# A change to a kernel

A Trainium2 kernel in raw Bass for eight cores. Each change is traced through the code before it is run; then its result is given, and at the end why.

## The inputs

From the reference program:

~~~python
D_MODEL = 1024
BATCH = 8
SEQ = 2048
DEPTH = 1
DEC_BATCH = 128
DEC_SEQ = 1
GLA_HEADS = 4
GLA_DK = 64
GLA_DV = 128
GLA_QK = GLA_HEADS * GLA_DK
GLA_V = GLA_HEADS * GLA_DV
GLA_RANK = 16
GLA_GATE_TEMP = 16.0
SSD_HEADS = 8
SSD_HEADDIM = 64
SSD_INNER = SSD_HEADS * SSD_HEADDIM
SSD_GROUPS = 2
SSD_STATE = 64
CONV_W = 4
SSD_CONV_DIM = SSD_INNER + 2 * SSD_GROUPS * SSD_STATE
CHUNK = 64
EPS = 1e-6
PROJ_SIZES = (GLA_QK, GLA_QK, GLA_V, GLA_V, GLA_RANK, SSD_INNER, SSD_CONV_DIM, SSD_HEADS, D_MODEL, D_MODEL)
IN_DIM = sum(PROJ_SIZES)
def setup_inputs(seed: int = 0) -> dict:
    key = jax.random.key(seed)
    ks = jax.random.split(key, 20)
    f = jnp.float32
    def nrm(k, shape, s):
        return jax.random.normal(k, shape, f) * s
    dt0 = jnp.exp(jax.random.uniform(ks[12], (DEPTH, SSD_HEADS), f, math.log(1e-3), math.log(1e-1)))
    return {
        'x_prompt': nrm(ks[0], (BATCH, SEQ, D_MODEL), 1.0),
        'x_sample': nrm(ks[1], (DEC_BATCH, DEC_SEQ, D_MODEL), 1.0),
        'state_gla': nrm(ks[2], (DEPTH, DEC_BATCH, GLA_HEADS, GLA_DK, GLA_DV), 1.0),
        'state_ssm': nrm(ks[3], (DEPTH, DEC_BATCH, SSD_HEADS, SSD_HEADDIM, SSD_STATE), 0.5),
        'state_conv': nrm(ks[4], (DEPTH, DEC_BATCH, CONV_W - 1, SSD_CONV_DIM), 1.0),
        'norm_g': 1.0 + nrm(ks[5], (DEPTH, D_MODEL), 0.02),
        'w_in': nrm(ks[6], (DEPTH, D_MODEL, IN_DIM), D_MODEL ** -0.5),
        'w_a2': nrm(ks[7], (DEPTH, GLA_RANK, GLA_QK), GLA_RANK ** -0.5),
        'b_a2': nrm(ks[8], (DEPTH, GLA_QK), 0.1),
        'gla_norm_g': 1.0 + nrm(ks[9], (DEPTH, GLA_V), 0.02),
        'conv_w': nrm(ks[10], (DEPTH, CONV_W, SSD_CONV_DIM), CONV_W ** -0.5),
        'conv_b': nrm(ks[11], (DEPTH, SSD_CONV_DIM), 0.01),
        'dt_bias': dt0 + jnp.log(-jnp.expm1(-dt0)),
        'a_log': jnp.log(jax.random.uniform(ks[13], (DEPTH, SSD_HEADS), f, 1.0, 16.0)),
        'd_skip': 1.0 + nrm(ks[14], (DEPTH, SSD_HEADS), 0.1),
        'ssd_norm_g': 1.0 + nrm(ks[15], (DEPTH, SSD_INNER), 0.02),
        'w_br_gla': nrm(ks[16], (DEPTH, GLA_V, D_MODEL), GLA_V ** -0.5),
        'w_br_ssd': nrm(ks[17], (DEPTH, SSD_INNER, D_MODEL), SSD_INNER ** -0.5),
        'w_out': nrm(ks[18], (DEPTH, D_MODEL, D_MODEL), D_MODEL ** -0.5),
        'final_norm_g': 1.0 + nrm(ks[19], (D_MODEL,), 0.02),
    }
~~~

## The kernel

This version passes the check below. Parts that the changes do not touch are left out, as marked.

~~~python
import numpy as np
from contextlib import ExitStack
from itertools import product
import concourse.bass as bass
import concourse.mybir as mybir
from concourse.bass_utils import run_bass_kernel_spmd
F32 = mybir.dt.float32
BF16 = mybir.dt.bfloat16
AF = mybir.ActivationFunctionType
ALU = mybir.AluOpType
AX = mybir.AxisListType
D = 1024
T = 2048
# ... lines 14 to 17 left out
SC = 256
NSC = T // SC
NCH = T // 128
class Sig:
    def __init__(self, sem, keys, step=1):
        self.sem = sem
        self.step = step
        self.count = {k: step * (i + 1) for i, k in enumerate(keys)}
        self.made = 0
    def at(self, *key):
        return self.sem, self.count[key]
    def up(self, *key):
        self.made += self.step
        assert self.count[key] == self.made, (key, self.made)
        return self.sem, self.step
def bc_rows(ap1d, nparts, n, off=0):
    return bass.AP(ap1d.tensor, off, [[0, nparts], [1, n]])
def dap(t, off, pat):
    return bass.AP(t.tensor, off, pat)
def v4(ap, h):
    return ap.rearrange("p (h i) -> p h i", h=h)
SAMPLE_F = {(0, 1): ("qk", "ad"), (0, 2): ("v", "g", "aT"), (0, 3): ("a2", "xc", "buf"), (0, 4): ("z", "u0"), (0, 5): ("u1",),
            (4, 1): ("o",), (7, 1): ("ga0",), (7, 2): ("brg0", "ssum"), (7, 3): ("ga1",), (7, 4): ("brg1",),
            (8, 0): ("gb1",), (8, 1): ("brs1",), (8, 4): ("out0", "out1")}
SAMPLE_T = {(0, 0): ("xnT",), (4, 5): ("ogT",), (7, 6): ("yT",), (8, 3): ("mT",)}
def ring_orders():
    f, c_, t_ = [], [], []
    def conv(s, cc):
        if s < NSC and cc % 2 == 0:
            f.append(("cv", s, cc))
    t_ += [("x", 0), ("x", 1)]
    for cc in range(6):
        conv(0, cc)
# ... lines 51 to 62 stand in the diff
            f += [("out", p - 2, 0, 0), ("out", p - 2, 0, 1)]
        if p == NSC:
            f += [("s", "gb0"), ("s", "brs0")]
        if p + 1 < NSC:
            t_.append(("x", 2 * p + 3))
        if p < NSC:
            c_ += [("cum", 2 * p), ("bcu0", 2 * p), ("bcu1", 2 * p)]
            f += [("kq", p, i) for i in range(4)]
        if 2 <= p:
            f += [("out", p - 2, 1, 0), ("out", p - 2, 1, 1)]
        if p < NSC:
            c_ += [("cum", 2 * p + 1), ("bcu0", 2 * p + 1), ("bcu1", 2 * p + 1)]
        for i in range(8):
            c = 2 * p + i // 4
            if p < NSC:
                if i % 4 == 0:
                    c_ += [("bx", c), ("sc", c), ("a", c, "c")]
                    t_.append(("kb", c))
                    if i:
                        t_.append(("yg", c - 1))
                    f += [("v", c), ("g", c)]
                elif i % 4 == 1:
                    c_ += [("o", c), ("kv", c)]
                    f.append(("z", c))
                elif i % 4 == 2:
                    c_ += [("y", c), ("h", c)]
                else:
                    t_.append(("og", c))
            if 1 <= p <= NSC:
                f += [("gate", p - 1, i), ("br", p - 1, i)]
# ... lines 93 to 95 left out
            t_ += [("s", n) for n in SAMPLE_T.get((p, i), ())]
    return f, c_, t_
RING_F, RING_C, RING_T = ring_orders()
def build_program():
# ... lines 100 to 120 left out
    with ExitStack() as st:
        def sb(name, shape, dt):
            return st.enter_context(nc.sbuf_tensor(name, shape, dt))
# ... lines 124 to 143 left out
        pt = st.enter_context(nc.psum_tensor("pt", [128, 1024], BF16))
# ... lines 145 to 186 left out
        yg = sb("yg", [128, 512], BF16)
        sqj = sb("sqj", [128, 512], BF16)
        ogT = sb("ogT", [128, 2, 4, SC], BF16)
# ... lines 190 to 192 left out
        diffs = [v4(yx[:, :], 4), tg[:, :, :].rearrange("p a (b c) -> p (a b) c", c=128)]
# ... lines 194 to 198 left out
        SS, CC, TT, two = range(NSC), range(NCH), range(NCH), range(2)
# ... lines 200 to 214 left out
        d_xt = [sig("d_xt%d" % i, range(i, NCH, 2), step=16) for i in two]
        xsq = sig("xsq", TT)
        rstd1 = sig("rstd1", keys=[(t, n) for t in range(4) for n in ("ln", "exp")])
        rstd3 = sig("rstd3", keys=[(t, n) for t in range(4, NCH) for n in ("mean", "pow")])
# ... lines 219 to 250 left out
        ogt = sig("ogt", CC); ogc = sig("ogc", CC); ygt = sig("ygt", CC); ygc = sig("ygc", CC)
        d_xr = [sig("d_xr%d" % i, SS, step=16) for i in two]
        gam = sig("gam", SS, range(8)); brm = sig("brm", SS, range(8))
# ... lines 254 to 262 left out
        p_pe = sig("p_pe", keys=[(n,) for n in ["xnT", "qk", "ad", "v", "g", "aT", "a2", "xc", "buf", "z", "u0", "u1", "xcA", "xcB", "o", "ogT",
# ... lines 264 to 270 left out
        p_dve = sig("p_dve", keys=[("xnT",), ("a",), ("dt",), ("a2",), ("buf",)] + [("cv", w, cc) for w in range(4) for cc in range(6)] + [("dA",)]
                    + [k for j in range(8) for k in [("Gu", j)] + [("Gr", j, r) for r in range(4)]]
                    + [("xdt",), ("Hu", 0), ("Hr", 0), ("Hu", 1), ("Hr", 1), ("og",), ("Hu", 2), ("Hr", 2), ("ogT",)]
# ... lines 274 to 280 left out
        e_vgz = {n: sig("e_" + n, range(1), step=16) for n in ("v", "g", "z", "u", "dt", "dA", "ba", "a", "buf")}
# ... lines 282 to 304 left out
        for c in CC:
# ... lines 306 to 319 left out
            freed[("og", c)] = ogc.at(c)
            freed[("yg", c)] = ygc.at(c)
        for n in ("qk", "v", "g", "z", "u0", "u1", "aT", "xcA", "xcB", "o"):
            freed[("s", n)] = p_act.at(n)
        for n in ("xnT", "a2", "buf", "ogT", "ssum", "mT", "out0", "out1"):
# ... lines 325 to 333 left out
        bank_of, before = {}, {}
        for order, ring in ((RING_F, banks[0:3]), (RING_C, banks[3:7]), (RING_T, [pt])):
# ... lines 336 to 354 left out
        ogT_f = ogT[:, 1, :, :].rearrange("p a b -> p (a b)").bitcast(F32)
# ... lines 356 to 373 left out
        cst1 = ogT[0:3, 0, :, :].rearrange("p a b -> p (a b)").bitcast(F32)
# ... lines 375 to 384 left out
        def tensor_program(e):
# ... lines 386 to 401 left out
            def proj_tok(out, c, c0, n):
                if c == 0:
                    weight(c0, c0 + n)
                sl = slice((c % 2) * 128, (c % 2) * 128 + 128)
                for kc in range(8):
                    i = mm(out, xnT[c // 2 % 3][:, kc, sl], w_in_bf[:, kc, c0:c0 + n], kc == 0, kc == 7)
# ... lines 408 to 414 left out
            def conv_proj(s, c0):
                b = v4(take("cv", s, c0)[:, :], 2)
# ... lines 417 to 429 left out
            def cumulate(c):
# ... lines 431 to 434 left out
                for g in range(2):
                    b = v4(take("bcu%d" % g, c)[:, :], 4)
# ... lines 437 to 449 left out
            def sample(p, i):
# ... lines 451 to 470 left out
                elif (p, i) == (0, 3):
# ... lines 472 to 480 left out
                    e.wait_ge(*e_vgz["buf"].at(0))
# ... lines 482 to 495 left out
                elif (p, i) == (4, 5):
                    b = take("s", "ogT")
                    e.wait_ge(*p_dve.at("og"))
                    e.transpose(b[:, 0:64], ogs[0:64, :], ident_bf[0:64, 0:64]).then_inc(*p_pe.up("ogT"))
                elif p == 7 and i in (1, 3):
                    s_proj("ga%d" % (i // 2), C_GA + i // 2 * 512, 512)
                elif p == 7 and i in (2, 4):
                    e.wait_ge(*p_dve.at("ogT"))
# ... lines 504 to 510 left out
                    b = take("s", "yT")
                    e.wait_ge(*p_dve.at("yn1"))
                    e.transpose(b[:, 0:128], ynd[:, :], ident_bf[:, :]).then_inc(*p_pe.up("yT"))
                elif (p, i) == (8, 0):
                    s_proj("gb1", C_GB + 512, 512)
                elif (p, i) == (8, 1):
                    s_branch("brs1", ynT3, wbrs, 1)
                elif (p, i) == (8, 3):
                    b = take("s", "mT")[:, 0:8 * NS].rearrange("p (kc t) -> p kc t", kc=8)
                    e.wait_ge(*p_pool.at("mrg1"))
                    for kc in range(8):
                        ins = e.transpose(b[:, kc, :], xm[:, kc * 128:(kc + 1) * 128], ident_bf[0:NS, 0:NS])
                    ins.then_inc(*p_pe.up("mT"))
                elif (p, i) == (8, 4):
                    e.wait_ge(*p_dve.at("mT"))
                    for half in range(2):
                        b = take("s", "out%d" % half)
                        for kc in range(8):
                            ins = mm(b[0:NS, :], mTs[:, kc, :], wout[:, kc, half * 512:(half + 1) * 512], kc == 0, kc == 7)
                        ins.then_inc(*p_pe.up("out%d" % half))
            def ssd_transpose(c):
                b = take("yg", c)
                e.wait_ge(*ygd.at(c))
                for cc in range(4):
                    i = e.transpose(b[:, cc * 128:(cc + 1) * 128], yg[:, cc * 128:(cc + 1) * 128], ident_bf[:])
                i.then_inc(*ygt.up(c))
            def x_phase(p):
                if p < NSC:
                    proj(take("a", p)[0:16, 0:SC], p, C_A, 16).then_inc(*amm_.up(p))
                    bdt = take("dt", p)[:, 0:16].rearrange("p (t h) -> p t h", t=2)
# ... lines 541 to 546 stand in the diff
                    for cc in range(4):
                        i = e.transpose(b[0:NS, cc * 128:(cc + 1) * 128], xcT[:, cc, :], ident_f[:, :])
                    i.then_inc(*p_pe.up("xcA"))
                    b = take("s", "xcB")
                    for cc in (4, 5):
                        i = e.transpose(b[0:NS, (cc - 4) * 128:(cc - 3) * 128], xcT[:, cc, :], ident_f[:, :])
                    i.then_inc(*p_pe.up("xcB"))
                if p + 1 < NSC:
                    norm_transpose(2 * p + 2)
                if p < NSC:
                    if p == 0:
                        e.wait_ge(*d_wa2.at(0))
                    bv = v4(take("w2", p)[:, :], 2)
                    e.wait_ge(*alrc.at(p))
                    for cc in range(2):
                        i = mm(bv[:, cc, :], wa2[:, cc * 128:(cc + 1) * 128], alr[:, :], True, True)
# ... lines 563 to 570 stand in the diff
                    s_branch("brs0", ynT3, wbrs, 0)
                if p + 1 < NSC:
                    norm_transpose(2 * p + 3)
                if p < NSC:
                    cumulate(2 * p)
                    for i in range(4):
                        b = take("kq", p, i)
                        proj(b[:, 0:SC], p, (C_K, C_Q)[i // 2] + (i % 2) * 128, 128).then_inc(*kqm.up(p, i))
                if 2 <= p:
                    out_proj(p - 2, 1)
                if p < NSC:
                    cumulate(2 * p + 1)
            def recur_a(c):
                s, sl = c // 2, slice((c % 2) * 128, (c % 2) * 128 + 128)
                b = take("bx", c)
                e.wait_ge(*csil.at(s, 6))
                for cc in range(4):
                    i = e.transpose(b[:, cc * 128:(cc + 1) * 128], xsT[s % 2][:, cc, sl], ident_f[:])
                i.then_inc(*bxt.up(c))
                b = take("sc", c)[:, 0:256].rearrange("p (g i) -> p g i", g=2)
                mm(b, BT[s % 2][:, sl], Cpad[s % 2][:, :, sl], True, True).then_inc(*scmm.up(c))
                proj_tok(take("v", c)[:, :], c, C_V, 512).then_inc(*vmm.up(c))
                b = v4(take("a", c, "c")[:, :], 4)
                e.wait_ge(*kqd.at(s, 3))
                for cc in range(2):
                    i = mm(b[:, 2 * cc:2 * cc + 2, :], ktT[:, cc, sl], qpad[:, 2 * cc:2 * cc + 2, sl], True, True)
                i.then_inc(*amm.up(c))
                b = take("kb", c)
                for cc in range(2):
                    e.transpose(b[:, cc * 128:(cc + 1) * 128], ktT[:, cc, sl], ident_bf[:])
                e.transpose(b[:, 256:384], BT[s % 2][:, sl], ident_bf[:]).then_inc(*kbt.up(c))
                proj_tok(take("g", c)[:, :], c, C_G, 512).then_inc(*gmm.up(c))
            def recur_o(c):
                sl = slice((c % 2) * 128, (c % 2) * 128 + 128)
                b = v4(take("o", c)[:, :], 4)
# ... lines 606 to 609 left out
                for h in range(4):
                    mm(b[:, h, :], ATm[:, h, :], vtok[:, h * 128:(h + 1) * 128], True, False)
                    i = mm(b[:, h, :], qpad[:, h, sl], S_bf[:, h // 2, :], False, True)
# ... lines 613 to 636 left out
            def gate_and_branch(s, m):
                ms = slice(m * 128, (m + 1) * 128)
                b = v4(take("gate", s, m)[:, :], 2)
# ... lines 640 to 642 left out
                b = v4(take("br", s, m)[:, :], 2)
                if m == 0:
                    if s == 0:
                        e.wait_ge(*fold.at("s", 3))
                    e.wait_ge(*ogc.at(2 * s + 1))
                    e.wait_ge(*ygc.at(2 * s + 1))
                for i, (w, src) in enumerate(((wbrg, ogT), (wbrs, ygT))):
                    for cc in range(4):
                        ins = mm(b[:, i, :], w[:, cc, ms], src[:, s % 2, cc, :], cc == 0, cc == 3)
                ins.then_inc(*brm.up(s, m))
            def y_phase(p):
                for i in range(8):
# ... lines 655 to 664 left out
                    if p < NSC and i % 4 == 3:
# ... lines 666 to 669 left out
                        ins.then_inc(*ogt.up(c))
                    if i in (0, 2, 4) and p + 1 < NSC:
                        conv_proj(p + 1, i)
                    if p < NSC and i == 4:
                        ssd_transpose(c - 1)
# ... lines 675 to 690 left out
            e.wait_ge(*hup.at(NCH - 1, "add"))
# ... lines 692 to 699 left out
                i = mm(banks[5][0:4, (cc - 4) * 128:(cc - 3) * 128], xbc_raw[:, cc, 0:4], ident_f[:], True, True)
            i.then_inc(*stt_pe.up("c1"))
            x_phase(NSC)
            y_phase(NSC)
            x_phase(NSC + 1)
        def scalar_program(e):
            def act(out, in_, func, **kw):
                return e.activation(out=out, in_=in_, func=func, **kw)
            def copy(out, in_):
                return e.activation(out=out, in_=in_, func=AF.Identity)
            def norm_square(t):
                e.wait_ge(*d_xt[t % 2].at(t))
                if t > 1:
                    e.wait_ge(*xtr.at(t - 2))
                for k in pieces(t // 2 - 2):
                    if t % 2 == 0 and k[1] % 3 == 1:
                        e.wait_ge(*s_st[1].at(*k))
                        e.wait_ge(*piece_read(k))
                if t % 2 and t > 1:
                    e.wait_ge(*csil.at(t // 2 - 1, 6))
                act(xnb[t % 2][:, :], xb[t % 2][:], AF.Square, accum_out=ss[:, t % 2:t % 2 + 1]).then_inc(*xsq.up(t))
            def norm_scale(t):
                e.wait_ge(*(rstd1.at(t, "exp") if t < 4 else rstd3.at(t, "pow")))
                act(xnb[t % 2][:, :], xb[t % 2][:], AF.Identity, scale=sm[:, t % 2:t % 2 + 1]).then_inc(*xns.up(t))
            def normalise(t):
                r = sm[:, t % 2:t % 2 + 1]
                norm_square(t)
                e.wait_ge(*xsq.at(t))
                act(r, ss[:, t % 2:t % 2 + 1], AF.Ln, scale=1.0 / D, bias=EPS).then_inc(*rstd1.up(t, "ln"))
# ... lines 729 to 734 stand in the diff
            def conv_copy(s, c0):
                e.wait_ge(*cvm.at(s, c0))
                if s and c0 == 0:
                    e.wait_ge(*carry.at(s - 1))
                copy(xbc_raw[:, c0:c0 + 2, 3:SC + 3], v4(bank_of[("cv", s, c0)][:, :], 2)).then_inc(*xbcc.up(s, c0))
            def conv_base(s, c0):
                if c0:
                    e.wait_ge(*csil.at(s, c0 - 1))
                else:
                    if s:
                        e.wait_ge(*csil.at(s - 1, 6))
                    e.wait_ge(*xtr.at(2 * s + 1))
                for cc in (c0, c0 + 1):
                    act(cacc[cc % 2][:, :], v4(bank_of[("cv", s, c0)][:, :], 2)[:, cc % 2, :], AF.Identity, scale=cw(3, cc), bias=cb[:, cc:cc + 1]).then_inc(*cvb.up(s, cc))
            def conv_silu(s, cc):
                pb = s % 2
                e.wait_ge(*conv.at(s, cc, 2))
                if cc < 4:
                    act(xsT[pb][:, cc, :], cacc[cc % 2][:, :], AF.Silu).then_inc(*csil.up(s, cc))
                elif cc == 4:
                    act(BT[pb][:, :], cacc[0][:, :], AF.Silu).then_inc(*csil.up(s, 4))
                else:
                    for g in range(2):
                        pr = slice(64 * g, 64 * g + 64)
                        act(Cpad[pb][pr, g, :], cacc[1][pr, :], AF.Silu).then_inc(*csil.up(s, 5 + g))
            def decays(c):
                for g in range(2):
                    pr = slice(64 * g, 64 * g + 64)
                    bv = v4(bank_of[("bcu%d" % g, c)][:, :], 4)
                    e.wait_ge(*dif.at(c, g))
                    if c > 1 and g == 0:
                        e.wait_ge(*ymm.at(c - 2))
                    act(decay[:, c % 2, 4 * g:4 * g + 4, :], diffs[g], AF.Exp).then_inc(*dec.up(c, g))
                    if c > 1 and g == 0:
                        e.wait_ge(*hup.at(c - 2, "mul"))
                    act(ecum[c % 2][pr, :, :], bv[pr, :, :], AF.Exp).then_inc(*ecu.up(c, g))
            def final_square(s, ti):
                e.wait_ge(*res.at(s, ti, 1))
                if s:
                    e.wait_ge(*rstd2.at(s - 1, ti, "mean"))
                act(mrgT[:, :, ti * 128:(ti + 1) * 128], xb[ti][:].rearrange("p (a b) -> p a b", a=8), AF.Square,
                    accum_out=ss[:, 14 + ti:15 + ti]).then_inc(*fsq.up(s, ti))
            def x_phase(p):
# ... lines 778 to 783 stand in the diff
                    e.wait_ge(*e_vgz["g"].at(0))
                    e.wait_ge(*e_vgz["z"].at(0))
                    s_copy(xcs[:, 0:512], "xcA")
                    s_copy(xcs[:, 512:768], "xcB")
                if p < NSC:
                    e.wait_ge(*dtr.at(p))
                    act(dtt[:, :, :], dtt[:, :, :], AF.Exp).then_inc(*dtx.up(p, "e"))
                    if p == 1:
                        e.wait_ge(*p_dve.at("dt"))
                        act(sm[0:NS, 24:32], sm[0:NS, 24:32], AF.Exp).then_inc(*p_act.up("dte"))
                    bv = v4(bank_of[("w2", p)][:, :], 2)
                    e.wait_ge(*w2m.at(p))
                    if p:
                        e.wait_ge(*kqd.at(p - 1, 3))
                        e.wait_ge(*eblc.at(p - 1))
                    else:
                        e.wait_ge(*k_prm.at("nba2"))
                    if p == 1:
                        e.wait_ge(*e_vgz["u"].at(0))
                    for k in pieces(p - 1):
                        if k[1] % 3 % 2 == 0:
                            e.wait_ge(*s_st[0].at(*k))
                            e.wait_ge(*piece_read(k))
                    for cc in range(2):
                        act(eb[:, cc, :], bv[:, cc, :], AF.Exp, scale=-1.0, bias=nba2[:, cc:cc + 1]).then_inc(*ebx.up(p, "e%d" % cc))
                    if p == 1:
                        e.wait_ge(*p_dve.at("a2"))
                        act(a_s, a_s, AF.Exp, scale=-1.0).then_inc(*p_act.up("ae"))
                    e.wait_ge(*dtx.at(p, "e"))
                    act(dtt[:, :, :], dtt[:, :, :], AF.Ln, bias=1.0).then_inc(*dtx.up(p, "ln"))
                    if p == 1:
                        e.wait_ge(*p_act.at("dte"))
                        act(sm[0:NS, 24:32], sm[0:NS, 24:32], AF.Ln, bias=1.0).then_inc(*p_act.up("dtl"))
                    e.wait_ge(*ebx.at(p, "e1"))
                    act(eb[:, :, :], eb[:, :, :], AF.Ln, bias=1.0).then_inc(*ebx.up(p, "ln"))
# ... lines 819 to 826 stand in the diff
                    e.wait_ge(*ebe.at(p))
                    act(enb[:, :, :], bpos[:, :, :], AF.Exp, scale=1.0 / 16).then_inc(*enbe.up(p))
                    if p == 1:
                        e.wait_ge(*p_dve.at("dA"))
                        act(sm[0:NS, 32:40], sm[0:NS, 32:40], AF.Exp).then_inc(*p_act.up("dA"))
                        e.wait_ge(*p_act.at("al"))
                        act(a_s, a_s, AF.Exp, scale=-1.0 / 16).then_inc(*p_act.up("aa"))
                    decays(2 * p)
                if 2 <= p:
                    final_square(p - 2, 0)
                if p < NSC:
                    decays(2 * p + 1)
                if p == NSC:
                    s_tanh(gbS[0], "gb0", "thb0")
                if 2 <= p:
                    final_square(p - 2, 1)
                if p == 0:
                    e.wait_ge(*e_x.at(0))
                    act(xn_s, x_s, AF.Square, accum_out=ss[0:NS, 2:3]).then_inc(*p_act.up("sqx"))
                    e.wait_ge(*p_act.at("sqx"))
                    act(sm[0:NS, 2:3], ss[0:NS, 2:3], AF.Ln, scale=1.0 / D, bias=EPS).then_inc(*p_act.up("lnx"))
                    e.wait_ge(*p_act.at("lnx"))
                    act(sm[0:NS, 2:3], sm[0:NS, 2:3], AF.Exp, scale=-0.5).then_inc(*p_act.up("rx"))
                    e.wait_ge(*p_act.at("rx"))
                    act(xn_s, x_s, AF.Identity, scale=sm[0:NS, 2:3]).then_inc(*p_act.up("xn"))
            def s_copy(dst, name):
                e.wait_ge(*p_pe.at(name))
                copy(dst, bank_of[("s", name)][0:NS, 0:dst.shape[1]]).then_inc(*p_act.up(name))
            def s_tanh(dst, name, key):
                e.wait_ge(*p_pe.at(name))
                act(dst, bank_of[("s", name)][0:NS, :], AF.Tanh, scale=0.5).then_inc(*p_act.up(key))
            def sample(p, i):
# ... lines 859 to 864 left out
                elif (p, i) == (0, 2):
# ... lines 866 to 868 left out
                    copy(alr[0:16, 0:NS], bank_of[("s", "aT")][0:16, 0:NS]).then_inc(*p_act.up("aT"))
                elif (p, i) == (0, 3):
                    e.wait_ge(*p_pe.at("xc"))
                    copy(xcT, bank_of[("s", "xc")][:, 0:6 * NS].rearrange("p (c s) -> p c s", c=6)).then_inc(*p_act.up("xcp"))
# ... lines 873 to 900 left out
                elif (p, i) == (8, 0):
                    e.wait_ge(*ogd.at(NCH - 1))
                    e.wait_ge(*yzd.at(NCH - 1))
# ... lines 904 to 907 left out
            def gate_tanh(p, i):
# ... lines 909 to 913 left out
                act(tg[:, :, :], v4(bank_of[("gate", p - 1, i)][:, :], 2), AF.Tanh, scale=0.5).then_inc(*gth.up(p - 1, i))
            def y_phase(p):
                for i in range(8):
                    c = 2 * p + i // 4
                    sl = slice((c % 2) * 128, (c % 2) * 128 + 128)
                    chunk, gates = p < NSC, 1 <= p <= NSC
                    if chunk and i % 4 == 0:
                        e.wait_ge(*kbt.at(c))
                        if c:
                            e.wait_ge(*kvm.at(c - 1))
                        copy(kpad_diag, pt[:, 0:256].rearrange("p (c h d) -> p c h d", c=2, h=2)).then_inc(*kcp.up(c))
                        if c:
                            e.wait_ge(*hmm.at(c - 1))
                        copy(Bpad_diag, pt[:, 256:384].rearrange("p (g n) -> p g n", g=2)).then_inc(*bcp.up(c))
                        e.wait_ge(*vmm.at(c))
                        copy(vtok[:, :], bank_of[("v", c)][:, :]).then_inc(*vcp.up(c))
                        e.wait_ge(*gmm.at(c))
                        if c:
                            e.wait_ge(*ogd.at(c - 1))
                        act(gt[:, :], bank_of[("g", c)][:, :], AF.Silu).then_inc(*gsil.up(c))
                    if chunk and i % 4 == 1:
                        b = bank_of[("o", c)]
                        e.wait_ge(*omm.at(c))
                        if c:
                            e.wait_ge(*orst.at(c - 1, "mean"))
                        for h in range(4):
                            ins = act(sqj[:, h * 128:(h + 1) * 128], b[:, h * 128:(h + 1) * 128], AF.Square, accum_out=ss[:, 8 + h:9 + h])
                        ins.then_inc(*osq.up(c))
                        e.wait_ge(*zmm.at(c))
                        if c:
                            e.wait_ge(*yzd.at(c - 1))
                        act(zt[:, :], bank_of[("z", c)][:, :], AF.Silu).then_inc(*zsil.up(c))
# ... lines 946 to 951 stand in the diff
                        norm_scale(2 * p + 4)
                    if i in (0, 2, 4) and p + 1 < NSC:
                        conv_copy(p + 1, i)
                        conv_base(p + 1, i)
                    if chunk and i == 4:
                        ssd_copy(c - 1)
                    if chunk and i % 4 == 1:
                        e.wait_ge(*sup.at(c, "mul"))
                        copy(S_bf[:, :, :], S_f[:, :, :]).then_inc(*scp.up(c))
                    if chunk and i % 4 == 2:
                        e.wait_ge(*yzd.at(c))
                        if c:
                            e.wait_ge(*yrst.at(c - 1, "mean"))
                        for g in range(2):
                            ins = act(sqj[:, g * 256:(g + 1) * 256], yx[:, g * 256:(g + 1) * 256], AF.Square, accum_out=ss[:, 12 + g:13 + g])
                        ins.then_inc(*ysq.up(c))
# ... lines 968 to 980 stand in the diff
            e.wait_ge(*k_rep.at("A"))
            act(A_rep[:], A_rep[:], AF.Exp).then_inc(*k_expA.up(0))
            e.wait_ge(*k_zero.at("Bpad"))
            e.wait_ge(*k_prm.at("prm"))
            normalise(2)
            for c0 in (0, 2, 4):
                conv_copy(0, c0)
                if c0:
                    conv_silu(0, c0 - 2)
                    conv_silu(0, c0 - 1)
                conv_base(0, c0)
            conv_silu(0, 4)
            conv_silu(0, 5)
            normalise(3)
            for p in range(NSC):
                x_phase(p)
                y_phase(p)
            x_phase(NSC)
            y_phase(NSC)
            x_phase(NSC + 1)
        def vector_program(e):
            def tt(out, in0, in1, op):
                return e.tensor_tensor(out=out, in0=in0, in1=in1, op=op)
            def ts(out, in0, s1, s2, op0, op1=None):
                if op1 is None:
                    return e.tensor_scalar(out=out, in0=in0, scalar1=s1, scalar2=None, op0=op0)
                return e.tensor_scalar(out=out, in0=in0, scalar1=s1, scalar2=s2, op0=op0, op1=op1)
            def stt(out, in0, scalar, in1, op0, op1):
                return e.scalar_tensor_tensor(out=out, in0=in0, scalar=scalar, in1=in1, op0=op0, op1=op1)
            def norm_evacuate(t):
# ... lines 1011 to 1014 left out
                tt(xnT[s % 3][:, :, (t % 2) * 128:(t % 2) * 128 + 128], pt[:, :].rearrange("p (kc t) -> p kc t", kc=8),
# ... lines 1016 to 1033 left out
            def final_scale(s, ti):
                e.wait_ge(*rstd2.at(s, ti, "pow"))
                if s == 0 and ti == 0:
                    e.wait_ge(*d_fng.at(0))
                stt(xb[ti][:], xb[ti][:], sm[:, 40 + ti:41 + ti], fng_rep[:], ALU.mult, ALU.mult).then_inc(*fin.up(s, ti))
            def differences(c):
# ... lines 1040 to 1046 left out
                for g in range(2):
                    bv = v4(bank_of[("bcu%d" % g, c)][:, :], 4)
                    e.wait_ge(*bcu.at(c, g))
                    if g and c == 2:
                        e.wait_ge(*e_vgz["v"].at(0))
# ... lines 1052 to 1058 left out
            def x_phase(p):
# ... lines 1060 to 1065 left out
                if p < NSC:
# ... lines 1067 to 1074 left out
                    for cc in range(2):
                        for ci in range(2):
                            sl = slice(ci * 128, (ci + 1) * 128)
                            i = e.tensor_tensor_scan(out=bpos[:, cc, sl], data0=ones_f[:, :], data1=eb[:, cc, sl], initial=0.0,
                                                     op0=ALU.mult, op1=ALU.add)
                    i.then_inc(*scan.up(p))
                if 2 <= p:
                    residual(p - 2, 0)
                if p + 1 < NSC:
                    norm_evacuate(2 * p + 3)
                if p < NSC:
                    differences(2 * p)
                    e.wait_ge(*enbe.at(p))
                    for cc in range(2):
                        e.wait_ge(*kqm.at(p, cc))
                        tt(ktT[:, cc, :], bank_of[("kq", p, cc)][:, 0:SC], enb[:, cc, :], ALU.mult).then_inc(*kqd.up(p, cc))
                    for cc in range(2):
                        e.wait_ge(*kqm.at(p, 2 + cc))
                        for hh in range(2):
                            pr = slice(64 * hh, 64 * hh + 64)
                            i = stt(qpad[pr, 2 * cc + hh, :], bank_of[("kq", p, 2 + cc)][pr, 0:SC], 0.125, eb[pr, cc, :], ALU.mult, ALU.mult)
                        i.then_inc(*kqd.up(p, 2 + cc))
                if 2 <= p:
                    residual(p - 2, 1)
                if p < NSC:
                    differences(2 * p + 1)
                if p == NSC + 1:
                    e.wait_ge(*p_pool.at("fr"))
                    stt(xs2, xs2, sm[0:NS, 2:3], fng_rep[0:NS, :], ALU.mult, ALU.mult).then_inc(*p_dve.up("fin"))
                if p == NSC:
# ... lines 1105 to 1111 stand in the diff
            def s_gate(key, gate, tanh, name):
                e.wait_ge(*p_act.at(tanh))
                e.wait_ge(*p_pe.at(name))
                stt(gate, gate, 1.0, bank_of[("s", name)][0:NS, :], ALU.add, ALU.mult).then_inc(*p_dve.up(key))
            def update_gla(k):
                j, S = k[1], piece[k[1] % 3 % 2]
                e.wait_ge(*s_ld[j % 3 % 2].at(*k))
                e.wait_ge(*p_pool.at("kv", j))
                for r in range(4):
                    rs = slice(r * 128, (r + 1) * 128)
                    i = stt(S[:, rs], S[:, rs], a1[:, 4 * j + r:4 * j + r + 1], prod[:, rs], ALU.mult, ALU.add)
                i.then_inc(*p_dve.up("Gu", j))
            def accumulate_gla(k):
                j, S = k[1], piece[k[1] % 3 % 2]
                e.wait_ge(*p_dve.at("Gu", j))
                for r in range(4):
                    rs, q = slice(r * 128, (r + 1) * 128), q1[:, 4 * j + r:4 * j + r + 1]
                    if (j, r) == (0, 0):
                        ts(pacc, S[:, rs], q, None, ALU.mult).then_inc(*p_dve.up("Gr", 0, 0))
                    else:
                        e.wait_ge(*(p_dve.at("Gr", j, r - 1) if r else p_dve.at("Gr", j - 1, 3)))
                        stt(pacc, S[:, rs], q, pacc, ALU.mult, ALU.add).then_inc(*p_dve.up("Gr", j, r))
            def update_ssd(k):
                j, H = k[1], piece[k[1] % 3 % 2]
                e.wait_ge(*s_ld[j % 3 % 2].at(*k))
                e.wait_ge(*p_pool.at("xB", j))
                stt(H, H, dtA2[:, 1:2], prod, ALU.mult, ALU.add).then_inc(*p_dve.up("Hu", j))
            def reduce_ssd(k):
                j = k[1]
                e.wait_ge(*p_pool.at("HC", j))
                e.tensor_reduce(out=y2s[:, j * 8:j * 8 + 8], in_=prod.rearrange("p (q n) -> p q n", q=8), axis=AX.X, op=ALU.add).then_inc(*p_dve.up("Hr", j))
            def sample(p, i):
# ... lines 1144 to 1154 left out
                if (p, i) == (0, 0):
                    e.wait_ge(*p_pe.at("xnT"))
                    tt(xnTs, pt[:, 0:8 * NS].rearrange("p (kc t) -> p kc t", kc=8), ng.unsqueeze(2).broadcast_to([128, 8, NS]), ALU.mult).then_inc(*p_dve.up("xnT"))
# ... lines 1158 to 1162 left out
                elif (p, i) == (0, 3):
                    e.wait_ge(*p_pe.at("a2"))
                    e.wait_ge(*e_vgz["ba"].at(0))
# ... lines 1166 to 1185 left out
                elif (p, i) == (4, 6):
                    e.wait_ge(*p_pe.at("ogT"))
                    e.tensor_copy(out=ogTs, in_=pt[:, 0:64].rearrange("p (s h) -> p h s", h=4)).then_inc(*p_dve.up("ogT"))
# ... lines 1189 to 1211 left out
                elif (p, i) == (7, 7):
                    e.wait_ge(*p_pe.at("yT"))
                    for j in range(2):
                        pr = slice(64 * j, 64 * j + 64)
                        e.tensor_copy(out=ynT3[pr, :, :].rearrange("p (g h) s -> p g h s", g=2),
                                      in_=pt[pr, 0:128].rearrange("p (h j s g) -> p j g h s", h=2, j=2, g=2)[:, j]).then_inc(*p_dve.up("yT%d" % j))
                elif (p, i) == (8, 1):
                    s_gate("gb1", gbS[1], "thb1", "brs1")
                elif (p, i) == (8, 3):
                    e.wait_ge(*p_pe.at("mT"))
                    e.tensor_copy(out=mTs, in_=pt[:, 0:8 * NS].rearrange("p (kc t) -> p kc t", kc=8)).then_inc(*p_dve.up("mT"))
# ... lines 1223 to 1228 left out
            def gate_mul(p, i):
                e.wait_ge(*gth.at(p - 1, i))
                e.wait_ge(*brm.at(p - 1, i))
                stt(tg[:, :, :], tg[:, :, :], 1.0, v4(bank_of[("br", p - 1, i)][:, :], 2), ALU.add, ALU.mult).then_inc(*gmul.up(p - 1, i))
            def y_phase(p):
                for i in range(8):
                    c = 2 * p + i // 4
                    if p < NSC:
                        s, ci = p, c % 2
                        sl = slice(ci * 128, (ci + 1) * 128)
                        dc = decay[:, ci, :, :]
                        if i % 4 == 0:
# ... lines 1241 to 1254 left out
                            tt(ATm[:, :, :], v4(bank_of[("a", c, "c")][:, :], 4),
                               mask_bf[:, :].unsqueeze(1).broadcast_to([128, 4, 128]), ALU.mult).then_inc(*amd.up(c))
                            e.wait_ge(*ecu.at(c, 1))
                            for g in range(2):
                                pr = slice(64 * g, 64 * g + 64)
                                ins = tt(CsT[pr, :, :], ecum[ci][pr, :, :], Cpad[s % 2][pr, g, sl].unsqueeze(1).broadcast_to([64, 4, 128]), ALU.mult)
# ... lines 1261 to 1279 left out
                        elif i % 4 == 2:
                            b = bank_of[("o", c)]
                            e.wait_ge(*orst.at(c, "pow"))
                            e.wait_ge(*gsil.at(c))
                            if c:
                                e.wait_ge(*ogt.at(c - 1))
                            for h in range(4):
                                hs = slice(h * 128, (h + 1) * 128)
                                ins = stt(og[:, hs], b[:, hs], sm[:, 8 + h:9 + h], gt[:, hs], ALU.mult, ALU.mult)
                            ins.then_inc(*ogd.up(c))
                            e.wait_ge(*ymm.at(c))
                            e.wait_ge(*xdd.at(c, 1))
                            tt(yx[:, :], bank_of[("y", c)][:, :], yx[:, :], ALU.add).then_inc(*yxd.up(c))
                            if c:
                                e.wait_ge(*hcp.at(c - 1))
                                e.wait_ge(*hup.at(c - 1, "add"))
                            tt(hT_f[:, :, :], hT_f[:, :, :], ecum[ci][:, :, 127:128].broadcast_to([128, 4, 64]), ALU.mult).then_inc(*hup.up(c, "mul"))
                            e.wait_ge(*yxd.at(c))
                            e.wait_ge(*zsil.at(c))
                            tt(yx[:, :], yx[:, :], zt[:, :], ALU.mult).then_inc(*yzd.up(c))
                            e.wait_ge(*hup.at(c, "mul"))
                            e.wait_ge(*hmm.at(c))
                            tt(hT_f[:, :, :], hT_f[:, :, :], bank_of[("h", c)][:, 0:256].rearrange("p (h q) -> p h q", h=4), ALU.add).then_inc(*hup.up(c, "add"))
                        else:
                            e.wait_ge(*yrst.at(c, "pow"))
                            e.wait_ge(*yzd.at(c))
                            if c:
                                e.wait_ge(*ygt.at(c - 1))
                            for g in range(2):
                                gsl = slice(g * 256, (g + 1) * 256)
                                ins = ts(yg[:, gsl], yx[:, gsl], sm[:, 12 + g:13 + g], None, ALU.mult)
# ... lines 1311 to 1316 stand in the diff
            for n, t in (("S_f", S_f), ("S_bf", S_bf), ("hT_f", hT_f), ("hpad", hpad), ("xbc", xbc_raw), ("qpad", qpad),
                         ("C0", Cpad[0]), ("C1", Cpad[1]), ("kpad", kpad), ("Bpad", Bpad)):
                e.memset(t[:], 0.0).then_inc(*k_zero.up(n))
            e.wait_ge(*k_prmT.at(0))
            e.tensor_copy(out=prm[:], in_=banks[6][:, 0:48]).then_inc(*k_prm.up("prm"))
            e.wait_ge(*k_prm.at("prm"))
            ts(nba2[:], prm[:, 8:10], -1.0, None, ALU.mult).then_inc(*k_prm.up("nba2"))
            e.wait_ge(*k_prm.at("nba2"))
            e.wait_ge(*k_zero.at("Bpad"))
            e.wait_ge(*k_pool.at("ident_bf"))
            norm_evacuate(0)
            norm_evacuate(1)
            for c0 in (0, 2, 4):
                convolve(0, c0)
            e.wait_ge(*k_expA.at(0))
            ts(A_rep[:], A_rep[:], -1.0, None, ALU.mult).then_inc(*k_prm.up("A"))
            e.wait_ge(*k_prm.at("A"))
            for p in range(NSC):
                x_phase(p)
                y_phase(p)
            e.wait_ge(*stt_pe.at("h"))
            e.wait_ge(*ygd.at(NCH - 1))
            e.tensor_copy(out=hout.rearrange("p (g hh) n -> p hh g n", g=2),
                          in_=banks[3][0:64, :].rearrange("p (hh g n) -> p hh g n", hh=4, g=2)).then_inc(*stt_dve.up("h"))
            e.wait_ge(*stt_pe.at("c0"))
            e.tensor_copy(out=cst1, in_=banks[4][0:3, :]).then_inc(*stt_dve.up("c0"))
            e.wait_ge(*stt_pe.at("c1"))
            e.tensor_copy(out=cst2, in_=banks[5][0:3, 0:256]).then_inc(*stt_dve.up("c1"))
            x_phase(NSC)
            y_phase(NSC)
# ... lines 1347 to 1490 left out
        def sync_program(e):
# ... lines 1492 to 1497 left out
            def load_residual(s, ti):
                t = 2 * s + ti
                if t + 6 < NCH:
# ... lines 1501 to 1540 left out
            e.dma_start(out=buf_s, in_=sconv.rearrange("s r c -> (s r) c")).then_inc(*e_vgz["buf"].up(0))
            e.dma_start(out=ba2r, in_=bc_rows(b_a2, NS, 256)).then_inc(*e_vgz["ba"].up(0))
# ... lines 1543 to 1549 left out
            e.dma_start(out=d_v, in_=v_s).then_inc(*e_vgz["v"].up(0))
            e.wait_ge(*p_act.at("g"))
            e.dma_start(out=d_g, in_=g_s).then_inc(*e_vgz["g"].up(0))
            e.wait_ge(*p_act.at("z"))
            e.dma_start(out=d_z, in_=z_s).then_inc(*e_vgz["z"].up(0))
            e.wait_ge(*p_act.at("u1"))
            e.dma_start(out=convs[:, 2, :], in_=u_s).then_inc(*e_vgz["u"].up(0))
# ... lines 1557 to 1562 left out
            e.dma_start(out=d_dt, in_=sm[0:NS, 24:32]).then_inc(*e_vgz["dt"].up(0))
            load_x(7)
            e.wait_ge(*p_act.at("dA"))
            e.dma_start(out=d_dA, in_=sm[0:NS, 32:40]).then_inc(*e_vgz["dA"].up(0))
            e.wait_ge(*p_act.at("aa"))
            e.dma_start(out=d_a, in_=a_s).then_inc(*e_vgz["a"].up(0))
            e.wait_ge(*e_qk.at(0))
            e.wait_ge(*e_vgz["v"].at(0))
            e.wait_ge(*e_vgz["g"].at(0))
# ... lines 1572 to 1575 left out
            e.wait_ge(*e_vgz["a"].at(0))
            e.dma_start(out=split(a1, 2), in_=dap(d_a, 0, [[32, 2], [64, 64], [1, 32]])).then_inc(e_q1.sem, 16)
            for p in range(1, NSC + 2):
                s, ps = p - 2, pieces(p)
                if p == NSC:
                    e.wait_ge(*sup.at(NCH - 1, "mul"))
# ... lines 1582 to 1587 left out
                if p == NSC:
                    e.wait_ge(*bxt.at(NCH - 1))
# ... lines 1590 to 1612 left out
                if p == 3:
                    e.wait_ge(*p_dve.at("Gr", 7, 3))
                    for n in ("z", "dt", "dA"):
                        e.wait_ge(*e_vgz[n].at(0))
# ... lines 1617 to 1628 left out
            e.wait_ge(*e_vgz["u"].at(0))
# ... lines 1630 to 1652 left out
def _in_maps(inputs):
# ... lines 1654 to 1662 left out
    for c in range(8):
# ... lines 1664 to 1669 left out
        maps.append(m)
# ... lines 1671 to 1687 left out
~~~

## The check

Each version is built for the chip and then run in the instruction-level simulator with its race detector on. The run must end, and the outputs must be finite and agree with the reference within bounds. A version can fail by a data race, a semaphore race, a deadlock, NaN or inf, wrong values, a read of memory that it has not written, or a refusal by the build. The simulator fills memory that was never written with NaN and refuses most reads of bytes that still belong to an earlier tile.

## Change 1, to the kernel above

~~~diff
--- before.py
+++ after.py
@@ -51,12 +51,12 @@
     for p in range(NSC + 2):
         if p < NSC:
             f += [("a", p), ("dt", p)]
+        if 1 <= p <= NSC:
+            t_.append(("yg", 2 * p - 1))
         if p == 1:
             f += [("s", "xcA"), ("s", "xcB")]
         if p + 1 < NSC:
             t_.append(("x", 2 * p + 2))
-        if 1 <= p <= NSC:
-            t_.append(("yg", 2 * p - 1))
         if p < NSC:
             f.append(("w2", p))
         if 2 <= p:
@@ -541,6 +541,8 @@
                     for ti in range(2):
                         i = proj_tok(bdt[:, ti, :], 2 * p + ti, C_DT, 8)
                     i.then_inc(*dtm.up(p))
+                if 1 <= p <= NSC:
+                    ssd_transpose(2 * p - 1)
                 if p == 1:
                     e.wait_ge(*p_act.at("xc"))
                     b = take("s", "xcA")
@@ -563,8 +565,6 @@
                     i.then_inc(*w2m.up(p))
                 if 2 <= p:
                     out_proj(p - 2, 0)
-                if 1 <= p <= NSC:
-                    ssd_transpose(2 * p - 1)
                 if p == NSC:
                     s_proj("gb0", C_GB, 512)
                     e.wait_ge(*p_dve.at("yT1"))
@@ -729,6 +729,13 @@
                 e.wait_ge(*rstd1.at(t, "ln"))
                 act(r, r, AF.Exp, scale=-0.5).then_inc(*rstd1.up(t, "exp"))
                 norm_scale(t)
+            def og_copy(c):
+                e.wait_ge(*ogt.at(c))
+                if c > 3 and c % 2 == 0:
+                    e.wait_ge(*brm.at(c // 2 - 2, 7))
+                if c == 2:
+                    e.wait_ge(*e_vgz["a"].at(0))
+                copy(ogT[:, c // 2 % 2, :, (c % 2) * 128:(c % 2) * 128 + 128], v4(pt[:, 0:512], 4)).then_inc(*ogc.up(c))
             def ssd_copy(c):
                 e.wait_ge(*ygt.at(c))
                 copy(ygT[:, c // 2 % 2, :, (c % 2) * 128:(c % 2) * 128 + 128], v4(pt[:, 0:512], 4)).then_inc(*ygc.up(c))
@@ -778,6 +785,8 @@
                 if p < NSC:
                     e.wait_ge(*amm_.at(p))
                     copy(alr[:, :], bank_of[("a", p)][0:16, 0:SC]).then_inc(*alrc.up(p))
+                if 1 <= p <= NSC:
+                    ssd_copy(2 * p - 1)
                 if 1 <= p and p + 1 < NSC:
                     norm_scale(2 * p + 3)
                 if p == 1:
@@ -819,8 +828,6 @@
                     if p == 1:
                         e.wait_ge(*p_act.at("ae"))
                         act(a_s, a_s, AF.Ln, bias=1.0).then_inc(*p_act.up("al"))
-                if 1 <= p <= NSC:
-                    ssd_copy(2 * p - 1)
                 if p < NSC:
                     e.wait_ge(*scan.at(p))
                     act(eb[:, :, :], bpos[:, :, :], AF.Exp, scale=-1.0 / 16).then_inc(*ebe.up(p))
@@ -946,6 +953,8 @@
                     if i in (2, 4, 6) and p + 1 < NSC:
                         conv_silu(p + 1, i - 2)
                         conv_silu(p + 1, i - 1)
+                    if chunk and i == 7:
+                        og_copy(c)
                     if gates:
                         gate_tanh(p, i)
                     if i == 6 and p + 2 < NSC:
@@ -968,13 +977,8 @@
                         e.wait_ge(*hup.at(c, "add"))
                         copy(hpad[0:64, :, 0:64], hT_f[0:64, :, :])
                         copy(hpad[64:128, :, 64:128], hT_f[64:128, :, :]).then_inc(*hcp.up(c))
-                    if chunk and i % 4 == 3:
-                        e.wait_ge(*ogt.at(c))
-                        if p > 1 and c % 2 == 0:
-                            e.wait_ge(*brm.at(p - 2, 7))
-                        if c == 2:
-                            e.wait_ge(*e_vgz["a"].at(0))
-                        copy(ogT[:, p % 2, :, sl], v4(pt[:, 0:512], 4)).then_inc(*ogc.up(c))
+                    if chunk and i == 3:
+                        og_copy(c)
                     sample(p, i)
             normalise(0)
             normalise(1)
@@ -1105,7 +1109,8 @@
                     s_gate("gb0", gbS[0], "thb0", "brs0")
                 if 2 <= p:
                     final_scale(p - 2, 0)
-                    final_scale(p - 2, 1)
+                    if p > NSC:
+                        final_scale(p - 2, 1)
                 if p == 4:
                     e.wait_ge(*e_x2.at(0))
                     ts(xdt2, x2, dtA2[:, 0:1], None, ALU.mult).then_inc(*p_dve.up("xdt"))
@@ -1311,6 +1316,8 @@
                             ins.then_inc(*ygd.up(c))
                     if 1 <= p <= NSC:
                         gate_mul(p, i)
+                    if i == 0 and 2 <= p:
+                        final_scale(p - 2, 1)
                     if i in (1, 3, 5) and p + 1 < NSC:
                         convolve(p + 1, i - 1)
                     sample(p, i)
~~~

### Trace

1. The diff, hunk by hunk.
 - RING_T: `("yg", 2p-1)` moves ahead of `("x", 2p+2)`. Resource: the single PSUM bank `pt`.
 - PE `x_phase`: `ssd_transpose(2p-1)` moves to just after `dtm`. Touches `pt`, `yg`, `ygt`.
 - ACT: new `og_copy(c)`, `pt` to `ogT`, waiting `ogt`, `brm` and `e_vgz["a"]`, raising `ogc`.
 - ACT `x_phase`: `ssd_copy(2p-1)` moves to just after the `alr` copy. Touches `pt`, `ygT`, `ygc`.
 - ACT `y_phase`: at i=7 `og_copy` now stands before `gate_tanh(p, i)`. At i=3 it stays at the end of the trip.
 - DVE: `final_scale(p-2, 1)` leaves `x_phase` for p=2..8 and goes into `y_phase` at i=0, after `gate_mul`. Touches `xb[1]`, `sm[:, 41]`, `fin`.

2. Does the ring order match the PE order?
 - For p=1 the list gives og(1), yg(1), x(4), x(5), then kb(2).
 - PE issues `ssd_transpose(1)`, then `norm_transpose(4)`, `norm_transpose(5)`, then `recur_a(2)`.
 - For p=7, p+1<NSC is false, so yg(13) is followed by kb(14). For p=8 only yg(15) is added.
 - The two orders agree.

3. Can the earlier `ssd_transpose(2p-1)` stall?
 - It waits `ygd.at(2p-1)`, raised by DVE at i=7 of `y_phase(p-1)`, before any DVE `x_phase(p)` work.
 - It also needs `pt` freed by `freed[("og", c)] = ogc.at(c)`, raised by ACT in that same earlier y_phase.
 - Neither source depends on `x_phase(p)`, so nothing stalls here.

4. Does the earlier `ssd_copy(2p-1)` keep `ygT` safe?
 - At p=4 it writes half 3%2=1 for c=7. The last readers of that half are the branch matmuls of s=1, issued in `y_phase(2)`.
 - `ygt(7)` is raised by a later PE matmul-class instruction. The Trainium skill's TensorE page says matmuls complete in program order, so `ygt(7)` implies those reads are done.
 - The value needed, `ygt(2p-1)`, comes after only `a` and `dt` on PE. `a` is consumed by the `alr` copy, which stands before it on ACT. This closes.

5. Are the waits of `og_copy` the same?
 - The old test was `p > 1 and c % 2 == 0` with `brm.at(p-2, 7)`. The new one is `c > 3 and c % 2 == 0` with `brm.at(c//2-2, 7)`.
 - c=4 gives (0,7) and c=14 gives (5,7), as p-2 did. c=2 still waits `e_vgz["a"]`.
 - The slice `(c % 2) * 128` and the half `c // 2 % 2` are the old indices. Identical.

6. `final_scale(s, 1)` coverage and order.
 - p=2..8 gives s=0..6 at i=0 of `y_phase(p)`. `y_phase(NSC)` is called, and `1 <= p` work there is not limited to p<NSC.
 - p=9 gives (7,0) and (7,1) in `x_phase`, since 9 > NSC. The order stays (s,0), (s,1), which `Sig.up` asserts.
 - Its wait, `rstd2` "pow", follows `final_square(p-2, 1)`, which ACT issues in `x_phase(p)`.
 - The next write of `sm[:, 41]` follows `final_square(s+1, 1)`, which waits `res`, raised by DVE after this scale.
 - The sync lines that consume `fin` are left out. On the printed lines the ACT and PE work up to i=0 does not need `fin(p-2,1)`.

7. The swap of `og_copy` and `gate_tanh` at i=7: does ACT now wait for something that itself needs `gth(p-1, 7)`?
 - `og_copy(2p+1)` waits `ogt(2p+1)`. PE raises that after transposing `og` into `pt`, which needs `ogd(2p+1)` and `pt` free.
 - `ogd` is raised by DVE at i=6. The DVE work before it is `gate_mul(p, 5)`, needing `gth(p-1, 5)`, already issued by ACT. This part closes.
 - PE's gate and branch at m=7, if issued before the transpose, use ring F. The run gate5, br5, gate6, br6, gate7, br7 on three banks makes gate7 reuse the bank of br5 and br7 that of gate6. Both are free without `gth(p-1, 7)`. This part closes.
 - What remains is the tenant of `pt` just before `og(2p+1)`.

8. The previous tenant of `pt` at i=7, phase by phase.
 - On an ordinary phase, RING_T has kb(2p+1) and yg(2p) at i=4, then og(2p+1) at i=7. yg(2p) is freed by `ygc`, raised by ACT at i=4. That is fine.
 - p=4: `SAMPLE_T` adds `(4, 5): ("ogT",)`. It is freed by `p_dve.at("ogT")`, raised in the DVE branch `(4, 6)`, after `gate_mul(4, 6)`. That needs `gth(3, 6)`, which ACT issues at i=6. Fine.
 - p=7: `SAMPLE_T` adds `(7, 6): ("yT",)`, appended at the end of trip i=6. At i=7 `("og", 15)` follows directly, so og(15) inherits `pt` from yT.

9. Who frees yT?
 - Its `freed` entry is in left-out lines, but its printed reader is DVE, in `elif (p, i) == (7, 7):`. There `e.tensor_copy(... in_=pt[pr, 0:128] ...)` raises `p_dve.up("yT%d" % j)`.
 - Overwriting `pt` with og(15) must therefore wait for that DVE copy, and `p_dve` counts in program order.
 - On DVE, trip i=7 of `y_phase(7)` runs the `yg` block, then `gate_mul(p, i)`, then `sample(p, i)`. So the yT copy stands after `gate_mul(7, 7)`.
 - `gate_mul(7, 7)` begins with `e.wait_ge(*gth.at(p - 1, i))`, which is `gth.at(6, 7)`.
 - `gth.up(6, 7)` is on the activation inside `gate_tanh(7, 7)` on ACT.
 - After the change ACT meets `og_copy(15)` first, at `if chunk and i == 7: og_copy(c)`, and stands at `e.wait_ge(*ogt.at(c))`.

10. The loop closes.
 - ACT in `og_copy(15)` waits `ogt(15)` from PE.
 - PE, taking `pt` for og(15), waits for yT's evacuation by DVE.
 - DVE in `gate_mul(7, 7)` waits `gth(6, 7)` from ACT.
 - ACT has that tanh queued behind the wait it stands at, and the Trainium skill gives the ScalarE and VectorE queues as strict FIFO, so neither can pass its own wait.
 - Before the change ACT issued `gate_tanh(7, 7)` first and copied og at the end of the trip. DVE then passed the multiply, evacuated yT, and PE could transpose. The new position removes exactly that order.

11. Could the unseen `take` avoid the wait?
 - RING_T has the one bank `[pt]`, so any slot rule that protects the yT read must order og(15) after it. Without such a rule the earlier version would race.
 - The cycle involves no timing: it is met on every schedule in the last chunk phase, p=7. Phases 0 to 6 pass this point.

12. Weighing.
 - The moved transposes, the moved SSD copy, the `og_copy` indices and the delayed `final_scale` close on the printed lines.
 - The swap at i=7 forms a three-engine cycle at p=7, through the sample path's yT tenant of `pt`. No earlier race or wrong value was found.
 - The forecast is a hang with ACT, PE and DVE waiting on one another.

Verdict before the run: it deadlocks (chance of passing: 4 in 100).

### Result

The version deadlocked.

~~~text
DeadlockException: Deadlock detected!
simulate(): machine quiescent with 5 timeline(s) still parked — deadlock:
  Core 0: DVE waits for ACT, ACT waits for PE, PE waits for DVE.
  Core 0: DVE is stuck at I-8648 (EventSemaphore, just before kernel.py:1013): gth (Sem203) is 55 and must be >= 56. ACT I-6537 (Activation, kernel.py:707) would add 1, but comes 4 instructions after I-6533, where ACT is stuck; 8 more instructions would add to it.
  Core 0: ACT is stuck at I-6533 (EventSemaphore, just before kernel.py:709): ogt (Sem195) is 15 and must be >= 16. PE I-4761 (Matmult, kernel.py:669) would add 1, but comes 5 instructions after I-4756, where PE is stuck.
  Core 0: PE is stuck at I-4756 (EventSemaphore, just before kernel.py:669): p_dve (Sem219) is 101 and must be >= 103. DVE I-8652 (TensorCopy, kernel.py:1221) would add 1, but comes 4 instructions after I-8648, where DVE is stuck; 7 more instructions would add to it.
  Core 0: SP is stuck at I-9537 (EventSemaphore, just before kernel.py:1599): stt_dve (Sem214) is 0 and must be >= 1. DVE I-8656 (TensorCopy, kernel.py:1346) would add 1, but comes 8 instructions after I-8648, where DVE is stuck; 2 more instructions would add to it.
  Core 0: PL is stuck at I-9269 (EventSemaphore, just before kernel.py:1433): gmul (Sem204) is 55 and must be >= 56. DVE I-8650 (TensorScalarPtr, kernel.py:1013) would add 1, but comes 2 instructions after I-8648, where DVE is stuck; 8 more instructions would add to it.
~~~

## Trying a fix

Steps 8 to 10 found this cycle: `gth` 55 of 56 is `gate_tanh(7, 7)`, `ogt` 15 of 16 is og(15), and `p_dve` 101 of 103 is yT. Only that trip must copy last. Moving DVE's yT copy instead would also shift left-out `sample` lines.

~~~diff
--- before.py
+++ after.py
@@ -954,5 +954,5 @@
                         conv_silu(p + 1, i - 2)
                         conv_silu(p + 1, i - 1)
-                    if chunk and i == 7:
+                    if chunk and i == 7 and p < NSC - 1:
                         og_copy(c)
                     if gates:
@@ -978,5 +978,5 @@
                         copy(hpad[0:64, :, 0:64], hT_f[0:64, :, :])
                         copy(hpad[64:128, :, 64:128], hT_f[64:128, :, :]).then_inc(*hcp.up(c))
-                    if chunk and i == 3:
+                    if chunk and (i == 3 or (p, i) == (NSC - 1, 7)):
                         og_copy(c)
                     sample(p, i)
~~~

In the last chunk trip ACT raises `gth` to 56 first, DVE multiplies and evacuates yT, PE transposes og(15), and ACT copies it. `ogc` still rises once per chunk, in order, and no buffer is added. Phases 0 to 6 keep the new position. The remaining risk is phase 8, not reached in the run: the delayed `final_scale(6, 1)` and its left-out readers of `fin` could hide a second fault. The printed waits there close, so passing is likely. Chance of passing: 88 in 100.

The patched version passed the check.

The pass confirms that returning c=15 to the old order breaks the cycle and that phase 8 ends clean in the simulator; the patched version was not run on a chip. It cures the fault, giving up the early og copy in that trip. "would also shift left-out `sample` lines" holds only if the whole call moves: the printed `(7, 7)` branch could go before `gate_mul` alone, untested. The forecast's `fin` readers were a guess at left-out lines.

## Why change 1 failed

The rule is the code's own waits on the one bank `pt`, with ScalarE and VectorE as strict FIFO queues by the Trainium skill's PSUM page: a copy that waits for the next tenant may not overtake what the last tenant's reader needs. Before the change ACT issued the tanh first, so DVE could reach the yT copy. None of these waits depends on timing, so a chip would hang too (not run).

The trace in hindsight. The forecast was right, and by the real cause. Steps 8 to 10 decided it and hold; the message shows the same three edges.

Step 2's "For p=8 only yg(15) is added" passes over `(8, 3): ("mT",)` in `SAMPLE_T`, which follows yg(15) in both versions and leaves the order as stated.

Recounted: `gth(6, 7)` is the 56th count (7 times 8), and `ogt(15)` the 16th. Step 9 took yT's release to be the DVE copy although the `freed` entry is left out; the message supports it, with PE waiting on `p_dve` 103 and the first missing count on I-8652. Step 7's ring order for F and step 6's `fin` consumers rested on partly left-out lines; the run of the patched version met no fault from them in the simulator. The trace named no second fault, and none showed.

To carry over. When a copy that waits for a PSUM bank's next tenant moves ahead of another instruction on the same in-order engine, list every tenant that bank can have just before it, one-off sample tiles included, and check that no tenant's reader waits for the instruction overtaken, or is queued behind a wait for it.
